# A change to a kernel

A Trainium2 kernel in raw Bass. Each change is traced through the code before it is run; then its result is given, and at the end why.

## The inputs

From the reference program:

~~~python
D_MODEL = 1024
BATCH = 1
SEQ = 512
DEPTH = 1
CHUNK = 64
QBLK = 128
ATT_HEADS = 16
ATT_HEAD_DIM = 64
ATT_WIDTH = ATT_HEADS * ATT_HEAD_DIM
POOL_WINDOWS = (2, 4, 8, 16)
POOL_GROUPS = len(POOL_WINDOWS)
POOL_WIDTH = D_MODEL
POOL_GROUP_DIM = POOL_WIDTH // POOL_GROUPS
SSM_EXPAND = 2
SSM_INNER = SSM_EXPAND * D_MODEL
SSM_HEAD_DIM = 64
SSM_HEADS = SSM_INNER // SSM_HEAD_DIM
SSM_GROUPS = 4
SSM_HEADS_PER_GROUP = SSM_HEADS // SSM_GROUPS
SSM_STATE = 128
SSM_CONV = 4
SSM_CONV_DIM = SSM_INNER + 2 * SSM_GROUPS * SSM_STATE
N_BRANCHES = 3
N_EXPERTS = 16
N_EXPERT_GROUPS = 4
EXPERTS_PER_GROUP = N_EXPERTS // N_EXPERT_GROUPS
TOP_K = 2
EXPERT_DFF = 512
MOE_BLOCK = 256
DEEPNORM_ALPHA = (2 * DEPTH) ** 0.25
DEEPNORM_BETA = (8 * DEPTH) ** -0.25
LN_EPS = 1e-5
RMS_EPS = 1e-6
IN_SPLITS = (ATT_WIDTH, ATT_WIDTH, ATT_WIDTH, ATT_HEADS, POOL_WIDTH,
             SSM_INNER, SSM_CONV_DIM, SSM_HEADS, N_BRANCHES * D_MODEL)
IN_WIDTH = sum(IN_SPLITS)
DEPTH_2 = 2
def setup_inputs(seed=0):
    out = dict(first_inputs(seed))
    for name, value in second_inputs(seed + 1).items():
        if name != "x":
            out[name + "_2"] = value
    return out
def setup_inputs(seed=0):
    import zlib
    import numpy as np
    out = dict(_drawn_inputs(seed))
    spreads = {}
    factors = {'b_forget': 44.68,
     'pool_scale': 3.384,
     'conv_b': 8.0,
     'd_skip': 6.687,
     'ssm_norm_w': 3.836,
     'b_ada': 2.943,
     'ln_ffn_b': 2.697,
     'mla_q_norm_2': 8.0,
     'mla_kv_norm_2': 8.0,
     'ssm_log_dt_2': 61.976,
     'ssm_a_re_2': 64.0,
     'ssm_a_im_2': 55.736,
     'ssm_b_re_2': 64.0,
     'ssm_b_im_2': 64.0,
     'ssm_c_re_2': 64.0,
     'ssm_c_im_2': 64.0,
     'ssm_b_glu_2': 64.0,
     'mlp_b1_2': 8.0,
     'mlp_b2_2': 6.092,
     'mod_mix_b_2': 8.0,
     'mod_ffn_b_2': 5.072,
     'ln_mix_b_2': 3.735,
     'ln_ffn_b_2': 3.889}
    for name, (base, spread) in spreads.items():
        noise = np.random.default_rng([zlib.crc32(name.encode()), seed]).standard_normal(out[name].shape)
        drawn = base * np.exp(spread * noise) if base else spread * noise
        out[name] = __import__('jax').numpy.asarray(drawn.astype(out[name].dtype))
    for name, factor in factors.items():
        out[name] = (out[name] * factor).astype(out[name].dtype)
    return out
~~~

## The kernel

This version passes the check below. Parts that the changes do not touch are left out, as marked.

~~~python
from contextlib import ExitStack, contextmanager
import math
import concourse.bass as bass
from concourse import mybir
F32 = mybir.dt.float32
I32 = mybir.dt.int32
F32R = mybir.dt.float32r
ALU = mybir.AluOpType
ACT = mybir.ActivationFunctionType
AX = mybir.AxisListType
P = 128
D = 1024
KD = D // P
T = 512
TB = T // P
STRIP = 512
FT = STRIP // P
HALF = STRIP // 2
HT = HALF // P
HEADS, HD = 16, 64
# ... lines 21 to 38 left out
NE, EG, DFF = 16, 4, 512
# ... lines 40 to 42 left out
NBLK = NE + SPILL + 1
# ... lines 44 to 72 left out
    at, places = 0, {}
    for name, rows in VECTORS:
        if at % P + rows > P:
            at += P - at % P
        places[name] = (at, rows)
# ... lines 78 to 80 left out
    def __init__(self, eng, sem, base=0):
        self.eng, self.sem, self.base, self.n = eng, sem, base, 0
# ... lines 83 to 94 left out
        self.nc, self.stack, self.ins = nc, stack, ins
# ... lines 96 to 105 left out
        self.ps = stack.enter_context(nc.psum_tensor("banks", [P, 8, 512], F32))
    def sb(self, name, shape, dt=F32, stack=None):
        row = 4 * math.prod(shape[1:])
        return (stack or self.stack).enter_context(self.nc.sbuf_tensor(name, shape, dt, align_bytes=ALIGN if row >= ALIGN else 32))
# ... lines 110 to 123 left out
    places, groups = vector_places()
    k.places = places
    k.ident = k.sb("ident", [P, P])
    k.ones = k.sb("ones", [P, P])
    k.future_mask = k.sb("future_mask", [P, P])
    k.past_cap = k.sb("past_cap", [P, P])
    k.cols = k.sb("cols", [P, groups * P])
    k.eps_ln = k.sb("eps_ln", [P, 1])
    k.eps_rms = k.sb("eps_rms", [P, 1])
    k.silu_c = k.sb("silu_c", [P, 2, KD])
    k.mod = k.sb("mod", [P, 48 + 4 * 24])
    k.x = k.sb("x", [P, KD, T])
    k.rows = k.nc.dram_tensor("expert_rows", (NBLK * P, D), F32, kind="Internal").ap()
# ... lines 137 to 145 left out
def opening_stage(k, plain, xt, xn, qkv):
    ps, places, w_in, w_ada = k.ps, k.places, k.ins["w_in"][0], k.ins["w_ada"][0]
    groups = vector_places()[1]
    rows_of = {"conv_w": "k (j p) -> (k j) p", "ssm_a_re_2": "(two j) s -> j two s", "ssm_a_im_2": "(two j) s -> j two s"}
    HK = KD // 2
    STRIPS, WHOLE = 4, 2
    ADDED = tuple(st for st in range(STRIPS) if st != WHOLE)
    QK, QS = 2, 4
    with k.stage("opening", "rows_zeroed", "first_rows", "rows_loaded", *(f"x_loaded{b}" for b in range(TB)), "pool_step", "consts_ready",
# ... lines 155 to 158 left out
        rows = sb("rows", [P, groups, P])
# ... lines 160 to 165 left out
        spare = plain.rearrange("p v k t -> p (v k t)")
        size = HK * STRIP
        def half_strip(n):
            if n < 3:
                return k.mod_w[n]
            if n < 7:
                return spare[:, (n - 3) * size:(n - 2) * size].rearrange("p (k n) -> p k n", k=HK)
            return last_half[:]
# ... lines 174 to 275 left out
        def _(act):
# ... lines 277 to 311 left out
            for c in range(KD):
                if c % 2 == 0:
                    if c >= QS:
                        act.wait_ge(s["h_low"], c - QS + 1)
                    act.activation(q[:, c % QS, :], xn[:, c, :], ACT.Identity, scale=k.mod[:, KD + c:KD + c + 1],
                                   bias=k.mod[:, c:c + 1]).then_inc(s["h_act"], 1)
# ... lines 318 to 328 left out
        def _(dve):
# ... lines 330 to 337 left out
            def matvec(n):
                st = ADDED[n]
# ... lines 340 to 351 left out
            def modulation():
                b, first, then = places["b_ada"][0], FT * WHOLE, FT * (WHOLE + 1)
                mod, bias = k.mod[:, 0:2 * KD], k.cols[:, b:b + 2 * KD]
                dve.wait_ge(s["whole_done"], 1)
                dve.tensor_tensor(mod[:, first:then], ps[:, 5, 0:FT], bias[:, first:then], ALU.add).then_inc(s["mod_step"], 1)
                dve.wait_ge(s["cols_summed"], len(ADDED))
                dve.tensor_tensor(mod[:, 0:first], ps[:, 6, 0:first], bias[:, 0:first], ALU.add).then_inc(s["mod_step"], 1)
                dve.tensor_tensor(mod[:, then:], ps[:, 6, first:first + FT], bias[:, then:], ALU.add).then_inc(s["mod_step"], 1)
                dve.wait_ge(s["mod_step"], 3)
                dve.tensor_scalar(k.mod[:, KD:2 * KD], k.mod[:, KD:2 * KD], 1.0, None, ALU.add).then_inc(s["mod_step"], 1)
            def low(n):
                dve.wait_ge(s["w_high"], n + 1)
                raw, w = (f_raw[:], f_parts) if n == 0 else (k.qkv_raw[:, 0, n - 1], qkv[:, n - 1])
                dve.tensor_tensor(w[:, 1], raw, w[:, 0].bitcast(F32), ALU.subtract).then_inc(s["w_low"], 1)
# ... lines 366 to 398 left out
    for j, first in enumerate((Q0, K0, V0)):
# ... lines 400 to 402 left out
def columns(w, first, n=STRIP):
    return w[:, bass.ds(first, n)].rearrange("(k p) n -> p k n", p=P)
class Halves:
    def __init__(self, k, stack):
        self.k = k
        self.raw_loaded = [stack.enter_context(k.nc.semaphore(f"half_loaded{slot}")) for slot in range(4)]
        self.high_done, self.low_done, self.half_used = (stack.enter_context(k.nc.semaphore(f"half_{x}")) for x in ("high", "low", "used"))
        w_in, o = k.ins["w_in"][0], D // HALF
        gate = lambda branch: [columns(w_in, GATE0 + branch * D + n * HALF, HALF) for n in range(o)]
        rows = lambda w, first: [columns(w[first:first + D, :], n * HALF, HALF) for n in range(o)]
        self.sources, self.first = [], {}
# ... lines 414 to 419 left out
    def place(self, name, stack):
        self.parts = self.k.sb(name, [P, 2, 2, KD, HALF], F32R, stack)
    def place_shared(self, name, stack):
        self.parts, plain = shared(self.k, name, [P, 2, 2, KD, HALF], stack)
        return plain
    def load(self, sp, n):
        if n >= 4:
            sp.wait_ge(self.low_done, n - 3)
        sp.dma_start(raw_half(self.k, n), self.sources[n]).then_inc(self.raw_loaded[n % 4], 16)
    def high(self, act, n):
        act.wait_ge(self.raw_loaded[n % 4], 16 * (n // 4 + 1))
        if n >= 2:
            act.wait_ge(self.half_used, n - 1)
        act.activation(self.parts[:, n % 2, 0], raw_half(self.k, n), ACT.Copy).then_inc(self.high_done, 1)
    def low(self, dve, n):
        dve.wait_ge(self.high_done, n + 1)
        dve.tensor_tensor(self.parts[:, n % 2, 1], raw_half(self.k, n), self.parts[:, n % 2, 0].bitcast(F32), ALU.subtract).then_inc(self.low_done, 1)
    def product(self, pe, n, f, x, out, final):
        pe.wait_ge(self.low_done, n + 1)
        for kk in range(KD):
# ... lines 440 to 456 left out
class SplitProducts:
    SEMS = ("raw_loaded0", "raw_loaded1", "raw_loaded2", "raw_loaded3", "high_done", "low_done", "half_used", "x_high", "x_low")
    PRIMED = ("low_done", "half_used")
    def __init__(self, k, s, sb, parts=None):
        self.k, self.s = k, s
        self.parts = sb("w_parts", [P, 2, 2, KD, HALF], F32R) if parts is None else parts
# ... lines 463 to 465 left out
    def load(self, sp, n, src, base=0):
        if n >= 4:
            sp.wait_ge(self.s["low_done"], 1 + base + n - 3)
        elif not isinstance(base, int):
            sp.wait_ge(self.s["low_done"], 1 + base)
        sp.dma_start(self.raw(n), src).then_inc(self.s[f"raw_loaded{n % 4}"], 16)
    def high(self, act, n, base=0, rounds=0):
# ... lines 473 to 479 left out
    def low(self, dve, n, base=0):
        s = self.s
        dve.wait_ge(s["high_done"], base + n + 1)
        dve.tensor_tensor(self.parts[:, n % 2, 1], self.raw(n), self.parts[:, n % 2, 0].bitcast(F32),
                          ALU.subtract).then_inc(s["low_done"], 1)
    def products(self, pe, n, x, outs, base=0, start=True, stop=True, arriving=False, arrived=0):
# ... lines 486 to 497 left out
    def __init__(self, k, block, s, sb, w, x=None, then=None, x_parts=None, ahead=None, parts=None):
# ... lines 499 to 513 left out
        def _(pe):
            for n in range(self.HALVES):
                self.products(pe, n, self.x_parts, [k.ps[:, n * HT + f, :] for f in range(HT)], arriving=(n == 0 and x is not None))
            if then:
                then(pe)
    def scalar(self, act, epilogue=None):
        for kk in range(KD):
# ... lines 521 to 530 left out
        for kk in range(KD):
# ... lines 532 to 542 left out
def scan_softmax(k, s, units, scores, p_tiles, pt_tiles, values, nmax, rsum, rinv):
    ps, n_units = k.ps, len(units)
    def tensor(pe, i):
        base = n_units * i
# ... lines 547 to 557 left out
        def weigh(n):
            rows, b = units[n]
# ... lines 560 to 576 left out
        base = n_units * i
# ... lines 578 to 598 left out
    def scalar(act, i):
        base = n_units * i
# ... lines 601 to 614 left out
        for n in range(n_units):
            if n + 1 < n_units:
                exponent(n + 1)
# ... lines 618 to 624 stand in the diff
    MOD_SLOTS, MOD_HALVES = 3, 6
    MOD_STRIPS, MOD_KD = MOD_HALVES // 2, KD // 2
    MOD_TILES = MOD_STRIPS * FT
    GROUP = 32
    mod_matrices = (k.ins["mod_mix_w_2"], k.ins["mod_ffn_w_2"])
# ... lines 630 to 636 stand in the diff
        qt, kt = sb("qt", [P, 2, T]), sb("kt", [P, 2, T])
        v = sb("v", [P, 2, TB, P])
        p_tiles, pt_tiles, vt = scratch[:, 0:4, :], scratch[:, 4:6, :], scratch[:, 6, :]
        f_rows = sb("f_rows", [P, 2, 2, T])
        dt = scratch[DT_ROW:GATED, 7, :]
        eye, mask = sb("eye", [P, P], F32R), sb("mask", [P, P], F32R)
# ... lines 643 to 659 stand in the diff
            sp.dma_start(bias[:], k.ins["b_forget"].rearrange("l h -> h l")).then_inc(s["bias_loaded"], 16)
            for j in range(MOD_SLOTS):
# ... lines 662 to 671 left out
            for i in range(pairs):
                for j in range(MOD_HALVES):
                    if i >= 1 and i + 1 < pairs and j == MOD_SLOTS:
                        sp.wait_ge(s["max_done"], UNITS * i)
                        load_forget(i + 1)
# ... lines 677 to 689 stand in the diff
        def _(pe):
            def project(i, j, first, last):
                bank = (4, 5, 7)[j] if i == 0 else 7
                if first == 0:
                    pe.wait_ge(s["w_low"], 3 * i + j + 1)
                    if i > 0 and j == 0:
                        pe.wait_ge(s["v_copied"], i)
# ... lines 697 to 702 left out
                if last == KD:
                    mm.then_inc(s["proj_done"], 1)
# ... lines 705 to 709 left out
            def scores(i, b):
# ... lines 711 to 713 left out
                for hh in range(2):
                    unit, rows = UNITS * i + 2 * b + hh, slice(hh * HD, (hh + 1) * HD)
# ... lines 716 to 733 left out
            def weigh(i, b):
                if b == 0:
                    pe.wait_ge(s["v_copied"], i + 1)
# ... lines 737 to 739 left out
                for kb in range(b + 1):
                    for hh in range(2):
                        rows = slice(hh * HD, (hh + 1) * HD)
# ... lines 743 to 745 left out
            def sum_mod(i):
                pe.wait_ge(s["mod_used"], MOD_HALVES * (i + 1))
                for half in range(2):
                    for st in range(MOD_STRIPS):
# ... lines 750 to 755 stand in the diff
                for half in range(2):
                    for f in range(HT):
                        mm = pe.transpose(ps[:, 4 + half, HALF + f * P:HALF + f * P + n], mod_rows[:, half, f * P:(f + 1) * P], k.ident[0:n, 0:n])
                mm.then_inc(s["mod_turned"], 1)
# ... lines 760 to 764 left out
            for i in range(pairs):
                for b in range(duals):
# ... lines 767 to 775 left out
                    if i > 0 and b == 1:
                        pe.wait_ge(s["mod_copied"], i)
# ... lines 778 to 789 stand in the diff
                act.wait_ge(k.qkv_loaded[i % 2], 48 * (i // 2 + 1))
                if i > 0:
                    act.wait_ge(s["proj_done"], 3 * (i - 1) + j + 1)
                act.activation(parts[:, j, 0], raw[:, i % 2, j], ACT.Copy).then_inc(s["w_high"], 1)
            def evict(i, j):
                act.wait_ge(s["proj_done"], 3 * i + j + 1)
# ... lines 796 to 798 left out
            def copy_values(i):
                act.wait_ge(s["v_turned"], i + 1)
                act.activation(v[:, i % 2], ps[:, 7, :].rearrange("p (b n) -> p b n", b=TB), ACT.Copy).then_inc(s["v_copied"], 1)
# ... lines 802 to 810 left out
            def copy_turned(i, b):
                for hh in range(2):
                    unit, n = UNITS * i + 2 * b + hh, (b + 1) * P
                    act.wait_ge(s["turned"], unit + 1)
                    if unit >= 2:
                        act.wait_ge(s["weighed"], (unit - 2) // 2 + 1)
# ... lines 817 to 823 stand in the diff
                at = 48 + 48 * (first // (3 * KD)) + 3 * KD * layer + first % (3 * KD)
                dst = k.mod[:, at:at + MOD_TILES].rearrange("p (st e f) -> p st e f", st=MOD_STRIPS, e=2)
                src = ps[:, 4:6, HALF:].rearrange("p e (f n) -> p e f n", f=HT)[:, :, :, 0:MOD_STRIPS * GROUP:GROUP]
                for e in range(2):
                    ins = act.activation(dst[:, :, e, :], src[:, e].rearrange("p f n -> p n f"), ACT.Copy)
                ins.then_inc(s["mod_copied"], 1)
# ... lines 830 to 834 left out
            act.activation(f_e, f_e, ACT.Exp).then_inc(s["forget_act"], 1)
            act.wait_ge(s["forget_act"], 1)
# ... lines 837 to 842 stand in the diff
            copy_values(0)
            exponent(0, 0)
            for i in range(pairs):
                for b in range(duals):
                    if b + 1 < duals:
# ... lines 848 to 851 left out
                    if i > 0 and b == 1:
                        copy_mod(i - 1)
                    copy_turned(i, b)
                    if i > 0 and b == 0:
                        copy_rows(i - 1)
                    if i + 1 < pairs and b < 3:
# ... lines 858 to 865 stand in the diff
                dve.wait_ge(s["w_high"], 3 * i + j + 1)
                dve.tensor_tensor(parts[:, j, 1], raw[:, i % 2, j], parts[:, j, 0].bitcast(F32), ALU.subtract).then_inc(s["w_low"], 1)
# ... lines 868 to 890 left out
            def copy_out(i):
                dve.wait_ge(s["weighed"], duals * (i + 1))
                dve.tensor_copy(o[:, i, :], ps[:, 6, :]).then_inc(s["o_copied"], 1)
            mod_step = Steps(dve, s["mod_step"])
            def matvec(i, first, last):
# ... lines 896 to 920 left out
            dve.tensor_tensor_scan(f_sum, ones, f_ln, 0.0, ALU.mult, ALU.add).then_inc(s["f_summed"], 1)
# ... lines 922 to 924 left out
            per = MOD_HALVES * MOD_KD // duals
            for i in range(pairs):
                for b in range(duals):
                    if b + 1 < duals:
                        row_max(i, b + 1)
                    elif i + 1 < pairs:
                        row_max(i + 1, 0)
                    normalise(i, b)
                    if i > 0 and b == 0:
# ... lines 934 to 950 stand in the diff
    tiles = [("conv", 0, c) for c in range(NC_SSM)]
    for i in range(G_SSM):
# ... lines 953 to 962 left out
        self.at = 0
# ... lines 964 to 966 left out
def load_ssm(k, sp, t):
    raw = k.w[:].rearrange("p s n -> p (s n)")[:, t % 4 * KD * P:(t % 4 + 1) * KD * P].rearrange("p (k n) -> p k n", k=KD)
    sp.dma_start(raw, columns(k.ins["w_in"][0], ssm_column(t), P)).then_inc(k.ssm_loaded[t % 4], 16)
def ssm_stage(k, ys, halves, plain):
    ps = k.ps
    H, NH = R_SSM, G_SSM * R_SSM
# ... lines 973 to 978 left out
    place = {at: t for t, at in enumerate(tiles)}
    base = halves.first["merge_ssm"]
# ... lines 981 to 993 left out
        at = (RAWS + 2) * KD * P
# ... lines 995 to 1002 left out
        parts = halves.parts[:, 1].rearrange("p v k n -> p (v k n)").rearrange("p (s v k n) -> p s v k n", s=SPLITS, v=2, k=KD)
# ... lines 1004 to 1014 left out
        at = NC * T + T + CONV
# ... lines 1016 to 1063 left out
        def _(pool):
            for side in u:
                pool.memset(side[:, 0:CONV - 1], 0.0).then_inc(s["pool_zeroed"], 1)
            pool.memset(causal[:], 1.0).then_inc(s["pool_zeroed"], 1)
            pool.wait_ge(s["pool_zeroed"], 3)
            pool.affine_select(out=causal[:], in_=causal[:], compare_op=ALU.is_ge, fill=0.0, base=0, pattern=[[1, P]],
                               channel_multiplier=-1).then_inc(s["pool_zeroed"], 1)
# ... lines 1071 to 1202 left out
            def high(t):
                if t < TILES:
                    act.wait_ge(k.ssm_loaded[t % RAWS], 16 * (t // RAWS + 1))
                    if t >= SPLITS:
                        act.wait_ge(s["tile_done"], t - SPLITS + 1)
                    act.activation(parts[:, t % SPLITS, 0], raw[:, t % RAWS], ACT.Copy).then_inc(s["w_high"], 1)
# ... lines 1209 to 1325 left out
            def low(t):
                if t < TILES:
                    dve.wait_ge(s["w_high"], t + 1)
                    dve.tensor_tensor(parts[:, t % SPLITS, 1], raw[:, t % RAWS], parts[:, t % SPLITS, 0].bitcast(F32),
                                      ALU.subtract).then_inc(s["w_low"], 1)
# ... lines 1331 to 1480 left out
class LaterStrips:
# ... lines 1482 to 1486 left out
    def load(self, sp, n):
        s, HK = self.s, self.HK
        if n >= 2:
            sp.wait_ge(s["ada_used"], n - 1)
        src = columns(self.w[n % 2 * HK * P:(n % 2 + 1) * HK * P, :], (ADA_FIRST + n // 2) * STRIP)
        sp.dma_start(self.ring[:, n % 2], src).then_inc(s[f"ada_loaded{n % 2}"], 16)
    def matvec(self, dve, st):
# ... lines 1494 to 1498 left out
        for kk in range(KD):
# ... lines 1500 to 1511 left out
    def sums(self, pe, half):
# ... lines 1513 to 1515 left out
        for st in range(n):
# ... lines 1517 to 1520 left out
    def copy(self, act, half):
        s, n = self.s, ADA_STRIPS // 2 * FT
        act.wait_ge(s["ada_summed"], half + 1)
        at = ADA_FIRST * FT + n * half
        act.activation(self.k.mod[:, at:at + n], self.k.ps[:, (KD - 1, 0)[half], 0:n], ACT.Copy).then_inc(s["ada_copied"], 1)
    def bias(self, pool):
        s, k = self.s, self.k
        at, n = ADA_FIRST * FT, ADA_STRIPS * FT
        b = k.places["b_ada"][0] + at
        pool.wait_ge(s["ada_copied"], 2)
        pool.tensor_tensor(k.mod[:, at:at + n], k.mod[:, at:at + n], k.cols[:, b:b + n], ALU.add).then_inc(s["mod_step"], 1)
        pool.wait_ge(s["mod_step"], 1)
        pool.tensor_scalar(k.mod[:, 4 * KD:5 * KD], k.mod[:, 4 * KD:5 * KD], 1.0, None, ALU.add).then_inc(s["mod_step"], 1)
def merge_stage(k, name, branch, halves, x, kt, merged):
    ps = k.ps
    PER = D // HALF
    phases = 1 + kt // KD
    N = PER * phases
    base = halves.first[name]
    last = branch == 2
# ... lines 1541 to 1547 stand in the diff
            dt_room = sb("dt_room", [NH, 4, T])
            dt, acs, e, t1 = (dt_room[:, n, :] for n in range(4))
            t2, ones = (merged[0:NH, KD - 1 - n, :] for n in range(2))
        parts = k.hp if last else sb("x_parts", [P, 2, KD, T], F32R)
# ... lines 1552 to 1554 left out
        def _(sp):
# ... lines 1556 to 1561 left out
            else:
                sp.dma_start(dt, k.dt_raw).then_inc(s["dt_loaded"], 16)
# ... lines 1564 to 1576 left out
            else:
# ... lines 1578 to 1580 left out
                sp.wait_ge(s["dt_out"], 32)
        @block.tensor
        def _(pe):
            for n in range(done, N):
                phase = n // PER
                if last and n == 2 * PER - 1:
                    pe.wait_ge(s["gate_ready"], KD)
                    ada.sums(pe, 0)
                    pe.wait_ge(s["ada_copied"], 1)
# ... lines 1590 to 1594 left out
            if last:
                pe.wait_ge(s["vec_step"], 2 * HT)
                ada.sums(pe, 1)
        @block.scalar
        def _(act):
            def high(phase):
# ... lines 1601 to 1607 stand in the diff
                turn = n % PER == PER - 1 and n + 1 < N and (last or n >= PER)
                if turn:
# ... lines 1610 to 1619 left out
                if not last and n == 0:
                    act.wait_ge(k.small_loaded, 32)
                    act.activation(k.a_log[:], k.a_log[:], ACT.Exp).then_inc(s["dt_act"], 1)
                    act.wait_ge(s["dt_step"], 3)
                    act.activation(e, e, ACT.Exp).then_inc(s["dt_act"], 1)
                if not last and n == 1:
                    act.wait_ge(s["dt_step"], 4)
                    act.activation(t2, t1, ACT.Ln).then_inc(s["dt_act"], 1)
# ... lines 1628 to 1630 left out
        def _(dve):
            step = Steps(dve, s["vec_step"])
            def low(phase):
                for kk in range(KD):
                    dve.wait_ge(s["x_high"], KD * (phase - 1) + kk + 1)
                    dve.tensor_tensor(parts[:, 1, kk], x[:, (phase - 1) * KD + kk, :], parts[:, 0, kk].bitcast(F32),
                                      ALU.subtract).then_inc(s["x_low"], 1)
            dt_step = Steps(dve, s["dt_step"])
            def time_steps(n):
# ... lines 1640 to 1645 left out
                elif n == 1:
                    dve.wait_ge(s["dt_act"], 2)
                    dt_step(dve.tensor_scalar(t1, e, 1.0, None, ALU.add))
                elif n == 2:
                    dve.wait_ge(s["dt_act"], 3)
# ... lines 1651 to 1654 left out
                elif n == 3:
# ... lines 1656 to 1658 left out
                    dt_step(dve.scalar_tensor_tensor(out=dt, in0=dt, scalar=0.0, in1=t2, op0=ALU.max, op1=ALU.add))
                    dt_step(dve.tensor_scalar(t1, dt, k.a_log[:], -1.0, ALU.mult, ALU.mult))
                elif n == 4:
                    for c in range(TB):
                        mine = slice(c * P, (c + 1) * P)
# ... lines 1664 to 1670 stand in the diff
                if n % PER == PER - 1 and n + 1 < N and (last or n >= PER):
                    low(n // PER + 1)
                if n + 2 <= N and n + 2 > done:
                    halves.low(dve, base + n + 2)
                if n >= N - PER:
                    dve.wait_ge(halves.half_used, base + n + 1)
                    for c in tiles(n):
                        if branch == 0:
                            step(dve.tensor_tensor(merged[:, c, :], gate[:, c, :], ps[:, c, :], ALU.mult))
                        else:
                            step(dve.tensor_tensor(gate[:, c, :], gate[:, c, :], ps[:, c, :], ALU.mult))
                            step(dve.tensor_tensor(merged[:, c, :], merged[:, c, :], gate[:, c, :], ALU.add))
                if last and n in STRIP_AT:
# ... lines 1684 to 1693 stand in the diff
    gk, N = KD // groups, 2 * PER
    base = halves.first["pool"]
# ... lines 1696 to 1807 left out
def residual_stage(k, name, halves, x, x_parts, alpha, gate, mod_rows, first, router):
    ps = k.ps
    base, N = halves.first[name], D // HALF
    norm_sems = [f"norm_{x}" for x in TokenNorm.SEMS]
    with k.stage(name, "x_high", "x_low", "x_scaled", "seventh_done", "evicted", "rows_stored", "router_loaded", "wide_ready", *norm_sems) as (block, s, sb):
        sq, sums = sb("sq", [P, 2, T]), sb("sums", [P, 2, T])
# ... lines 1814 to 1816 left out
        def _(sp):
            k.clear(sp)
            for j in range(3):
                sp.dma_start(mod_rows[j:j + 1, :].rearrange("o (c p) -> p (o c)", p=P), k.mod[:, first + j * KD:first + (j + 1) * KD],
                             allow_slow_non_contiguous=True).then_inc(s["rows_stored"], 16)
            router.load(sp, s["router_loaded"])
            sp.wait_ge(s["rows_stored"], 48)
        @block.gpsimd
        def _(pool):
            router.widen(pool, first, s["router_loaded"], s["wide_ready"])
# ... lines 1827 to 1898 left out
class Router:
# ... lines 1900 to 1902 left out
        at = (k.nc.sbuf_top - self.ROOM) // ALIGN * ALIGN
        self.wide = k.nc.alloc_sbuf_tensor_at("router_wide", [P, KD, WIDE], F32, offset=at)
        self.br = k.nc.alloc_sbuf_tensor_at("router_b", [P, NE], F32, offset=at + 4 * KD * WIDE)
    def load(self, sp, loaded):
        sp.dma_start(self.wide[:, :, SHIFT:SHIFT + NE], self.k.ins["w_router"].rearrange("(k p) n -> p k n", p=P)).then_inc(loaded, 16)
        sp.dma_start(self.br[:], self.k.ins["b_router"].rearrange("(o n) -> o n", o=1).to_broadcast([P, NE])).then_inc(loaded, 16)
    def widen(self, pool, shift, loaded, done):
        k, at = self.k, self.k.places["ln_mix_b"][0]
# ... lines 1911 to 1913 left out
        for first, col in ((0, shift + KD), (SHIFT, shift)):
# ... lines 1915 to 1918 left out
class Experts:
# ... lines 1920 to 1926 left out
        self.parts, self.plain = shared(k, "expert_parts", [P, 2 * EH, KE * STRIP], stack)
        self.rows = k.rows.rearrange("(p n) d -> p n d", p=P)
# ... lines 1929 to 1945 left out
    def load(self, sp, n, h, e=None):
# ... lines 1947 to 1957 left out
    def high(self, act, n, h):
        act.wait_ge(self.raw_loaded[h], 16 * (n + 1))
        if n and h < 4:
            act.wait_ge(self.up_used, 4 * (n - 1) + h + 1)
        elif n:
            act.wait_ge(self.down_used, 2 * (n - 1) + h - 3)
        act.activation(self.high_part(h), self.raw(h), ACT.Copy).then_inc(self.high_done, 1)
    def low(self, dve, n, h):
        dve.wait_ge(self.high_done, self.done[n, h])
        dve.tensor_tensor(self.low_part(h), self.raw(h), self.high_part(h).bitcast(F32), ALU.subtract).then_inc(self.low_done, 1)
    def products(self, pe, n, h, out, x, first, start, stop):
        pe.wait_ge(self.low_done, self.done[n, h])
        for kk in range(KE):
# ... lines 1971 to 1975 left out
    ps = k.ps
# ... lines 1977 to 1993 left out
        xt = m.plain[:, 4:6].rearrange("p h n -> p (h n)").rearrange("p (b d) -> p b d", b=TB)
# ... lines 1995 to 2003 left out
        ones = sb("one_each", [P, NE])
        cnt, over, end, late = (sb(n, [P, NE]) for n in ("cnt", "over", "end", "late"))
        passed_by, pos, q, slot, low, cmp = (sb(n, [P, TB, NE]) for n in ("passed_by", "pos", "q", "slot", "low", "cmp"))
# ... lines 2007 to 2265 left out
    xt = m.plain[:, 4:6].rearrange("p h n -> p (h n)").rearrange("p (b d) -> p b d", b=TB)
    return xt, m.plain[:, 6, 0:D]
def experts_stage(k, m, mod_rows):
    ps = k.ps
# ... lines 2270 to 2276 left out
        xt, xt_plain = shared(k, "expert_xt", [P, 2, KD, P], tiles)
# ... lines 2278 to 2418 left out
            def copy_rows(n):
                act.wait_ge(s["spill_x_turned"], 1 + n + 1)
                act.wait_ge(s["up_done"], 1 + n)
                act.activation(xt_plain[:, 0, 0:4, :], ps[:, 0, :].rearrange("p (c n) -> p c n", c=4), ACT.Copy).then_inc(s["spill_x_copied"], 1)
# ... lines 2423 to 2474 left out
            def copy_rows(n):
                dve.wait_ge(s["spill_x_turned"], 1 + n + 1)
                dve.wait_ge(s["up_done"], 1 + n)
                dve.tensor_copy(xt_plain[:, 0, 4:8, :], ps[:, 1, :].rearrange("p (c n) -> p c n", c=4)).then_inc(s["spill_x_copied"], 1)
# ... lines 2479 to 2493 left out
    ps = k.ps
    with k.stage("combine", "first_scaled", "added", "vec_step", "mean_ready", "squared", "log_done", "root_done", "normed", "turned",
                 "x_ready") as (block, s, sb):
        rows = [m.plain[:, 2 * j:2 * j + 2].rearrange("p h n -> p (h n)").rearrange("p (b d) -> p b d", b=TB) for j in range(2)]
        xt, gate = combine_room(m)
# ... lines 2499 to 2501 left out
        def _(sp):
            k.clear(sp)
            sp.wait_ge(m.y_gathered[TB - 1], 32)
            latent(sp)
        @block.gpsimd
        def _(pool):
            for b in range(TB):
                for j in range(2):
                    pool.indirect_dma_start(rows[j][:, b, :], None, k.rows,
                                            bass.IndirectOffsetOnAxis(ap=m.slots[j][:, b:b + 1], axis=0)).then_inc(m.y_gathered[b], 16)
# ... lines 2512 to 2531 left out
        def _(pe):
            for b in range(TB):
                pe.wait_ge(s["normed"], b + 1)
                for c in range(KD):
                    mm = pe.transpose(ps[:, c, b * P:(b + 1) * P], rows[0][:, b, c * P:(c + 1) * P], k.ident[:])
                    if b == TB - 1:
                        mm.then_inc(s["turned"], 1)
# ... lines 2539 to 2579 left out
def latent_stage(k, loads, cq, ckv, k_pe, cos, sin):
    ps = k.ps
    half = ROPE // 2
    with k.stage("latent", "freq_ready", "pos_loaded", "h_ready", "pos_ready", "angle_done", "vec_step", "sin_done", "proj_done", "sq_done", "ms_done", "log_done",
# ... lines 2584 to 2591 left out
        NORMS = ((QL, 0, 2, "mla_q_norm_2"), (KVL, 2, 1, "mla_kv_norm_2"))
        @block.sync
        def _(sp):
            k.clear(sp)
            sp.dma_start(pos_i[:], k.ins["positions_2"]).then_inc(s["pos_loaded"], 16)
        @block.gpsimd
        def _(pool):
            for j in range(ROPE):
                pool.memset(freq[:, j:j + 1], ROPE_THETA ** (-2.0 * (j % half) / ROPE)).then_inc(s["freq_ready"], 1)
# ... lines 2601 to 2667 left out
def rotate(step, dve, out, src, raw, swapped, cos, sin, scale, last=None):
    half = ROPE // 2
# ... lines 2670 to 2682 left out
        self.k, self.s, self.ps = k, s, k.ps
# ... lines 2684 to 2693 left out
    ps = k.ps
    scale = 1.0 / math.sqrt(NOPE + ROPE)
# ... lines 2696 to 2700 left out
        last = u.LAST
# ... lines 2702 to 2878 left out
H_SCALE, H_SHIFT, X_SCALE, X_SHIFT, N_SCALE, N_SHIFT, O_SCALE, O_SHIFT, ROOM = range(9)
# ... lines 2880 to 2893 left out
        s, ones = self.s, self.k.ones[:]
        pe.wait_ge(s["d_added"], KD - 3)
        pe.matmul(self.mean, ones, self.d_sum, start=True, stop=False)
        pe.wait_ge(s["q_added"], KD - 3)
        pe.matmul(self.var, ones, self.q_sum, start=True, stop=False)
# ... lines 2899 to 2915 left out
        act.activation(self.q_sum, self.mean, ACT.Square, scale=1.0 / D).then_inc(s["spread"], 1)
# ... lines 2917 to 2919 left out
        act.activation(self.rstd, self.rstd, ACT.Ln, bias=self.k.eps_ln[:]).then_inc(s["log_done"], 1)
        act.wait_ge(s["log_done"], 1)
        act.activation(self.rstd, self.rstd, ACT.Exp, scale=-0.5).then_inc(s["root_done"], 1)
# ... lines 2923 to 2934 left out
        before = self.x[:, 0, :] if c == 1 else self.d_sum
# ... lines 2936 to 2941 left out
        before = self.sq[:, 0, :] if c == 1 else self.q_sum
# ... lines 2943 to 2972 left out
def tail_stage(k, layer, w_mix, x_parts, big, divided, out=None, ahead=None, beside=None):
    ps, w1, w2 = k.ps, k.ins["mlp_w1_2"][layer], k.ins["mlp_w2_2"][layer]
    mix, ffn, last = 48 + 24 * layer, 96 + 24 * layer, out is not None
    STEPS, RES = 2, KD // HT
    HK = K2 // STEPS
# ... lines 2978 to 3126 left out
            def high(n):
                act.wait_ge(k.raw_loaded[n % 4], 16 * (loads[n % 4] + n // 4 + 1))
                if n >= 2 and n != EXTRA:
                    act.wait_ge(s["tile_done"], tiles_to(n - 3 if n in (EXTRA + 1, EXTRA + 2) else n - 2))
                act.activation(w_part(n, 0), raw_half(k, n), ACT.Copy).then_inc(s["high_done"], 1)
# ... lines 3132 to 3230 left out
            def low(n):
                dve.wait_ge(s["high_done"], n + 1)
                dve.tensor_tensor(w_part(n, 1), raw_half(k, n), w_part(n, 0).bitcast(F32), ALU.subtract).then_inc(s["low_done"], 1)
# ... lines 3234 to 3501 left out
    def place(self, s, sb):
        self.s = s
        self.c = sb("c", [P, 2, S5_TILES, GC])
# ... lines 3505 to 3608 left out
        def _(pool):
            pool.memset(tab.k_t[:], 0.0).then_inc(s["zeroed"], 1)
            pool.wait_ge(s["b_turned"], 8)
            for n in range(2):
                pool.memset(x[n][:, :, :, 0:1], 0.0).then_inc(s["x_zeroed"], 1)
            pool.wait_ge(s["k_stored"], 16)
            pool.memset(x[2][:, :, :, 0:1], 0.0).then_inc(s["x_zeroed"], 1)
# ... lines 3616 to 3753 left out
            def high(b):
                act.wait_ge(s["copied"], 4 * b + 4)
                for c in of(b):
                    act.activation(g_parts[:, 0, c], g[:, c, :], ACT.Copy).then_inc(s["g_high"], 1)
# ... lines 3758 to 3839 left out
            def low(b):
                for i, c in enumerate(of(b)):
                    dve.wait_ge(s["g_high"], 2 * b + i + 1)
                    dve.tensor_tensor(g_parts[:, 1, c], g[:, c, :], g_parts[:, 0, c].bitcast(F32), ALU.subtract).then_inc(s["g_low"], 1)
# ... lines 3844 to 3936 left out
class S5Input:
    HK = KD // 2
# ... lines 3939 to 3945 left out
    def load(self, sp, n):
        w = self.k.ins["ssm_w_in_2"][0]
        rows, cols = slice(n % 2 * self.HK * P, (n % 2 + 1) * self.HK * P), slice(n // 2 * STRIP, (n // 2 + 1) * STRIP)
        sp.dma_start(self.raw(n), w[rows, cols].rearrange("(k p) n -> p k n", p=P)).then_inc(self.k.raw_loaded[n], 16)
    def high(self, act, n, done):
        act.wait_ge(self.k.raw_loaded[n], 16 * (self.k.raw_base[n] + 1))
        act.activation(self.half_of(n, 0), self.raw(n), ACT.Copy).then_inc(done, 1)
    def low(self, dve, n, done):
        dve.tensor_tensor(self.half_of(n, 1), self.raw(n), self.half_of(n, 0).bitcast(F32), ALU.subtract).then_inc(done, 1)
def s5_in_stage(k, u, source, tab, resp):
    ps = k.ps
    HK, LOADS = source.HK, source.LOADS
# ... lines 3958 to 3961 left out
        def _(sp):
            k.clear(sp)
            resp.load(sp)
        @block.gpsimd
        def _(pool):
            resp.zero(pool)
# ... lines 3968 to 3993 left out
        def _(dve):
            for n in range(2, LOADS):
                dve.wait_ge(s["high_done"], n - 1)
                source.low(dve, n, s["low_done"])
            dve.wait_ge(s["low_done"], 2)
            resp.vector(dve, tab)
        for slot in range(LOADS):
            k.raw_base[slot] += 1
def shared(k, name, shape, stack=None):
    at = -(-k.nc.sbuf_base // ALIGN) * ALIGN
    parts = k.sb(name, shape, F32R, stack)
    plain = k.nc.alloc_sbuf_tensor_at(name + "_plain", shape, F32, offset=at)
    return parts[:], plain[:]
def second_block(k, out, loads):
# ... lines 4008 to 4018 left out
    parts, plain = shared(k, "late_parts", [P, 2, 2, KD, HALF])
    late = [plain[:, n].rearrange("p v k n -> p (v k n)") for n in range(2)]
# ... lines 4021 to 4033 left out
def build(nc, ins, out):
    with ExitStack() as stack:
# ... lines 4036 to 4039 left out
        with ExitStack() as strips:
# ... lines 4041 to 4044 left out
            after, size = 2 * 3 * KD * P, KD // 2 * STRIP
# ... lines 4046 to 4048 left out
            mod_rows = nc.dram_tensor("mod_rows", (3, D), F32, kind="Internal").ap()
            with ExitStack() as mix:
                k.hp, plain = shared(k, "h_parts", [P, 2, KD, T], mix)
                k.dt_bias, k.a_log = (k.sb(name, [G_SSM * R_SSM, 1], stack=mix) for name in ("dt_bias", "a_log"))
                k.d_col = k.sb("d_col", [P, KI], stack=mix)
# ... lines 4054 to 4065 stand in the diff
                    ys_parts, ys = shared(k, "ys", [P, 2, KD, T], branch)
                    ys = ys.rearrange("p v k t -> p (v k) t")
                    halves_plain = halves.place_shared("ssm_parts", branch)
# ... lines 4069 to 4101 left out
~~~

## The check

Each version is built for the chip and then run in the instruction-level simulator with its race detector on. The run must end, and the outputs must be finite and agree with the reference within bounds. A version can fail by a data race, a semaphore race, a deadlock, NaN or inf, wrong values, a read of memory that it has not written, or a refusal by the build. The simulator fills memory that was never written with NaN and refuses most reads of bytes that still belong to an earlier tile.

## Change 1, to the kernel above

~~~diff
--- before.py
+++ after.py
@@ -618,7 +618,7 @@
             copy_turned(n)
     return tensor, vector, scalar
 SOFTMAX = ("scores_done", "exp_done", "probs_done", "turned", "turned_copied", "weighed", "max_done", "soft_step", "o_copied")
-def attention_stage(k, o, scratch, parts, halves):
+def attention_stage(k, o, scratch, parts, halves, spare):
     ps, w_in = k.ps, k.ins["w_in"][0]
     pairs, duals = HEADS // 2, TB
     UNITS = 2 * duals
@@ -630,7 +630,7 @@
     with k.stage("attention", "bias_loaded", "forget_step", "forget_act", "w_high", "w_low", "proj_done", "proj_copied", "v_turned", "v_copied",
                  "f_summed", "f_stored", "dt_copied", "dt_stored", "f_loaded0", "f_loaded1", "mask_ready", "scores_done", "max_done", "exp_done", "inv_done", "probs_done", "turned", "turned_copied",
                  "weighed", "o_copied", "mod_loaded0", "mod_loaded1", "mod_loaded2", "mod_step", "mod_used", "mod_summed",
-                 "mod_rows_copied", "mod_turned", "mod_copied", "mod_out", primed=("w_high", "w_low") * 3 + ("proj_done",)) as (block, s, sb):
+                 "mod_rows_copied", "mod_turned", "mod_copied", "late_loaded0", "late_loaded1", "late_loaded2", "late_used", "silu_wide", primed=("w_high", "w_low") * 3 + ("proj_done",)) as (block, s, sb):
         raw, mod_w = k.qkv_raw, k.mod_w
         bias = sb("bias", [HEADS, 1])
         f_v, f_e, f_ln, ones, f_sum = (scratch[0:HEADS, j, :] for j in (0, 1, 2, 3, 7))
@@ -643,17 +643,23 @@
         nmax, rsum, rinv = sb("nmax", [P, UNITS]), sb("rsum", [P, UNITS]), sb("rinv", [P, UNITS])
         mod_sum = sb("mod_sum", [P, 2, MOD_STRIPS, STRIP])
         mod_rows = sb("mod_rows", [MOD_STRIPS * GROUP, 2, HALF])
+        silu_wide = sb("silu_wide", [P, KD, GROUP])
+        late = [m.rearrange("p (k n) -> p k n", k=MOD_KD) for m in (spare, k.w[:, 0, KD // 2 * STRIP:], k.w[:, 1, 0:KD // 2 * STRIP])]
+        final = pairs - 1
         @block.sync
         def _(sp):
             k.clear(sp)
             def load_mod(m):
                 i, j = m // MOD_HALVES, m % MOD_HALVES
-                layer, strip_no = i // (pairs // 2), i % (pairs // 2) * MOD_STRIPS + j // 2
-                rows = slice(j % 2 * MOD_KD * P, (j % 2 + 1) * MOD_KD * P)
-                w = mod_matrices[strip_no // (3 * D // STRIP)][layer][rows, :]
+                st, half = (j, 0) if i == final else (j // 2, j % 2)
                 if m >= MOD_SLOTS:
                     sp.wait_ge(s["mod_used"], m - MOD_SLOTS + 1)
-                sp.dma_start(mod_w[m % MOD_SLOTS], columns(w, strip_no % (3 * D // STRIP) * STRIP)).then_inc(s[f"mod_loaded{m % MOD_SLOTS}"], 16)
+                sp.dma_start(mod_w[m % MOD_SLOTS], half_strip(i, st, half)).then_inc(s[f"mod_loaded{m % MOD_SLOTS}"], 16)
+            def half_strip(i, st, half):
+                layer, strip_no = i // (pairs // 2), i % (pairs // 2) * MOD_STRIPS + st
+                rows = slice(half * MOD_KD * P, (half + 1) * MOD_KD * P)
+                w = mod_matrices[strip_no // (3 * D // STRIP)][layer][rows, :]
+                return columns(w, strip_no % (3 * D // STRIP) * STRIP)
             def load_forget(i):
                 src = k.forget_store[2 * i:2 * i + 2, :].rearrange("(o h) t -> o h t", o=1).to_broadcast([P, 2, T])
                 sp.dma_start(f_rows[:, i % 2], src).then_inc(s[f"f_loaded{i % 2}"], 16)
@@ -677,13 +683,18 @@
                     if j == (MOD_SLOTS if i == 0 else 0) and i + 2 < pairs:
                         sp.wait_ge(s["w_low"], 3 * (i + 1))
                         load_qkv(k, sp, i + 2)
-                    if i == pairs - 1 and j == 0:
+                    if i == final - 1 and j == 0:
                         sp.wait_ge(s["w_low"], 3 * pairs)
-                        for n in range(3):
-                            halves.load(sp, n)
-                    if MOD_HALVES * i + j >= MOD_SLOTS:
+                        halves.load(sp, 0)
+                    if i == final - 1 and j >= MOD_SLOTS:
+                        st = j - MOD_SLOTS
+                        sp.dma_start(late[st], half_strip(final, st, 1)).then_inc(s[f"late_loaded{st}"], 16)
+                    if MOD_SLOTS <= MOD_HALVES * i + j < MOD_HALVES * final + MOD_SLOTS:
                         load_mod(MOD_HALVES * i + j)
-            sp.wait_ge(s["mod_used"], MOD_HALVES * pairs - 2)
+            sp.wait_ge(s["late_used"], 1)
+            halves.load(sp, 1)
+            halves.load(sp, 2)
+            sp.wait_ge(s["mod_summed"], pairs)
             halves.load(sp, 3)
             sp.wait_ge(s["dt_stored"], 16)
         @block.tensor
@@ -750,6 +761,17 @@
                         mm = pe.matmul(ps[st * GROUP:(st + 1) * GROUP, 4 + half, HALF:], k.ones[:, 0:GROUP],
                                        mod_sum[:, i % 2, st, half * HALF:(half + 1) * HALF], start=True, stop=True)
                 mm.then_inc(s["mod_summed"], 1)
+            def sum_late(half):
+                for kk in range(MOD_KD):
+                    for st in range(MOD_STRIPS):
+                        if kk == 0 and half == 1:
+                            pe.wait_ge(s[f"late_loaded{st}"], 16)
+                        elif kk == 0:
+                            pe.wait_ge(s[f"mod_loaded{st}"], 16 * (MOD_HALVES * final // MOD_SLOTS + 1))
+                        w = late[st] if half == 1 else mod_w[st]
+                        mm = pe.matmul(ps[st * GROUP:(st + 1) * GROUP, 7, :], silu_wide[:, half * MOD_KD + kk, :], w[:, kk, :],
+                                       start=(half == 1 and kk == 0), stop=(half == 0 and kk == MOD_KD - 1))
+                mm.then_inc(s["late_used" if half == 1 else "mod_summed"], 1)
             def turn_mod(i):
                 pe.wait_ge(s["mod_rows_copied"], i + 1)
                 n = MOD_STRIPS * GROUP
@@ -778,12 +800,17 @@
                     turn(i, b)
                     if i + 1 < pairs and b < 3:
                         project(i + 1, b, KD // 2, KD)
+                    if i == final and b == 0:
+                        pe.wait_ge(s["v_copied"], pairs)
+                        pe.wait_ge(s["silu_wide"], KD)
+                        sum_late(1)
+                    elif i == final and b == 2:
+                        sum_late(0)
                     weigh(i, b)
                     if i > 0 and b == 0:
                         turn_mod(i - 1)
             pe.wait_ge(s["turned_copied"], UNITS * pairs)
-            sum_mod(pairs - 1)
-            turn_mod(pairs - 1)
+            turn_mod(final)
         @block.scalar
         def _(act):
             def high(i, j):
@@ -817,7 +844,8 @@
                     act.activation(pt_tiles[:, hh, 0:n], ps[:, 4 + hh, 0:n], ACT.Copy).then_inc(s["turned_copied"], 1)
             def copy_rows(i):
                 act.wait_ge(s["mod_summed"], i + 1)
-                act.activation(mod_rows[:], ps[0:MOD_STRIPS * GROUP, 4:6, HALF:], ACT.Copy).then_inc(s["mod_rows_copied"], 1)
+                sums = ps[0:MOD_STRIPS * GROUP, 4:6, HALF:] if i < final else ps[0:MOD_STRIPS * GROUP, 7, :].rearrange("p (e n) -> p e n", e=2)
+                act.activation(mod_rows[:], sums, ACT.Copy).then_inc(s["mod_rows_copied"], 1)
             def copy_mod(i):
                 act.wait_ge(s["mod_turned"], i + 1)
                 layer, first = i // (pairs // 2), i % (pairs // 2) * MOD_TILES
@@ -837,6 +865,8 @@
             act.activation(f_ln, f_e, ACT.Ln, bias=1.0).then_inc(s["forget_act"], 1)
             evict(0, 0)
             high(1, 0)
+            for kk in range(KD):
+                act.activation(silu_wide[:, kk, :], k.ones[:, 0:GROUP], ACT.Copy, scale=k.silu_c[:, 1, kk:kk + 1]).then_inc(s["silu_wide"], 1)
             for j in range(1, 3):
                 evict(0, j)
                 high(1, j)
@@ -858,8 +888,12 @@
                         evict(i + 1, b)
                         if i + 2 < pairs:
                             high(i + 2, b)
-            copy_rows(pairs - 1)
-            copy_mod(pairs - 1)
+                    if i == final - 1 and b == duals - 1:
+                        act.wait_ge(s["proj_done"], 3 * pairs)
+                        halves.high(act, 0)
+                    if i == final and b == 2:
+                        copy_rows(final)
+            copy_mod(final)
         @block.vector
         def _(dve):
             def low(i, j):
@@ -934,17 +968,11 @@
                         copy_out(i - 1)
                     if i + 2 < pairs and b >= 1:
                         low(i + 2, b - 1)
-                    matvec(i, per * b, per * (b + 1))
-            copy_out(pairs - 1)
-        @block.gpsimd
-        def _(pool):
-            pool.wait_ge(s["mod_copied"], pairs)
-            for j, bias in enumerate(("mod_mix_b_2", "mod_ffn_b_2")):
-                at, b = 48 + 48 * j, k.places[bias][0]
-                pool.tensor_tensor(k.mod[:, at:at + 48], k.mod[:, at:at + 48], k.cols[:, b:b + 48], ALU.add).then_inc(s["mod_out"], 1)
-            pool.wait_ge(s["mod_out"], 2)
-            for first in range(48 + KD, 48 + 96, 3 * KD):
-                pool.tensor_scalar(k.mod[:, first:first + 2 * KD], k.mod[:, first:first + 2 * KD], 1.0, None, ALU.add).then_inc(s["mod_out"], 1)
+                    if i < final:
+                        matvec(i, per * b, per * (b + 1))
+                    elif b == 0:
+                        halves.low(dve, 0)
+            copy_out(final)
 SSM_PER = 2 + 2 * KG
 NC_SSM = 2 + KG
 def ssm_tiles():
@@ -1541,7 +1569,7 @@
     STRIP_AT = (1, 3, 4, 5, 6, 8, 9, 10)
     done = 2 if last else 0
     with k.stage(name, "x_high", "x_low", "gate_ready", "vec_step", "x_back", "ada_loaded0", "ada_loaded1", "ada_step", "ada_used", "ada_summed",
-                 "ada_copied", "mod_step", "dt_loaded", "dt_step", "dt_act", "dt_summed", "dt_out") as (block, s, sb):
+                 "ada_copied", "mod_step", "mod_out", "dt_loaded", "dt_step", "dt_act", "dt_summed", "dt_out") as (block, s, sb):
         ada = LaterStrips(k, s, sb) if last else None
         if not last:
             NH = G_SSM * R_SSM
@@ -1601,7 +1629,6 @@
                 for kk in range(KD):
                     act.activation(parts[:, 0, kk], x[:, (phase - 1) * KD + kk, :], ACT.Copy).then_inc(s["x_high"], 1)
             if not last:
-                halves.high(act, base)
                 halves.high(act, base + 1)
                 high(1)
             for n in range(N):
@@ -1664,7 +1691,6 @@
                         ins = dve.tensor_tensor_scan(acs[:, mine], ones[:, mine], t1[:, mine], 0.0, ALU.mult, ALU.add)
                     ins.then_inc(s["dt_summed"], 1)
             if not last:
-                halves.low(dve, base)
                 halves.low(dve, base + 1)
                 low(1)
             for n in range(N):
@@ -1684,10 +1710,17 @@
                     ada.matvec(dve, STRIP_AT.index(n))
                 if not last:
                     time_steps(n)
-        if last:
-            @block.gpsimd
-            def _(pool):
+        @block.gpsimd
+        def _(pool):
+            if last:
                 ada.bias(pool)
+            else:
+                for j, bias in enumerate(("mod_mix_b_2", "mod_ffn_b_2")):
+                    at, b = 48 + 48 * j, k.places[bias][0]
+                    pool.tensor_tensor(k.mod[:, at:at + 48], k.mod[:, at:at + 48], k.cols[:, b:b + 48], ALU.add).then_inc(s["mod_out"], 1)
+                pool.wait_ge(s["mod_out"], 2)
+                for first in range(48 + KD, 48 + 96, 3 * KD):
+                    pool.tensor_scalar(k.mod[:, first:first + 2 * KD], k.mod[:, first:first + 2 * KD], 1.0, None, ALU.add).then_inc(s["mod_out"], 1)
 def pool_stage(k, halves, pooled, merged):
     ps = k.ps
     PER, groups = D // HALF, len(POOL_WINDOWS)
@@ -4054,12 +4087,12 @@
                 merged = k.sb("merged", [P, KD, T], stack=mix)
                 with ExitStack() as branch:
                     o = k.sb("attended", [P, KD, T], stack=branch)
-                    with ExitStack() as front:
-                        qkv = k.sb("qkv_parts", [P, 3, 2, KD, P], F32R, stack=front)
-                        xt = merged[:].rearrange("p k t -> p (k t)").rearrange("p (b d) -> p b d", b=TB)
-                        opening_stage(k, plain, xt, o, qkv)
-                        attention_stage(k, o, merged, qkv, halves)
-                    halves.place("front_parts", branch)
+                    front_plain = halves.place_shared("front_parts", branch)
+                    size = 3 * 2 * KD * P
+                    qkv = halves.parts.rearrange("p s w k n -> p (s w k n)")[:, 0:size].rearrange("p (j w k n) -> p j w k n", j=3, w=2, k=KD)
+                    xt = merged[:].rearrange("p k t -> p (k t)").rearrange("p (b d) -> p b d", b=TB)
+                    opening_stage(k, plain, xt, o, qkv)
+                    attention_stage(k, o, merged, qkv, halves, front_plain.rearrange("p s w k n -> p (s w k n)")[:, size:])
                     merge_stage(k, "merge_att", 0, halves, o, KD, merged)
                     pool_stage(k, halves, o, merged)
                 with ExitStack() as branch:
~~~

### Trace

1. Hunks in order.
- Signature gains `spare`. The semaphore list drops `mod_out` and adds `late_loaded0..2`, `late_used`, `silu_wide`.
- New tensor `silu_wide` [P,8,32]. `late` is three 2048-word views: `spare` and two in `k.w`.
- sp: `load_mod` is split through `half_strip`, the last pair loads only m=42..44, late DMAs are added, and half loads move.
- pe: `sum_late` into bank 7; `sum_mod(pairs - 1)` is gone.
- act: `copy_rows` picks bank 7 for the last pair, the wide silu is built, and `halves.high(act, 0)` moves here.
- dve: no `matvec` in the last pair; `halves.low(dve, 0)` moves here.
- The bias additions on `k.mod` move from attention's pool to merge's pool, with `mod_out` listed there.
- build: `front_parts` is allocated before opening, and `qkv` becomes its first 6144 words.

2. Layout. `halves.parts` is 2·2·8·256 = 8192 words. `size` = 3·2·8·128 = 6144, so `spare` is words 6144..8191: 2048 = 4·512, which fits `"p (k n)"` with k=4. Slot 0 high is words 0..2047 (qkv j=0), slot 0 low is 2048..4095 (qkv j=1), and `spare` is slot 1 low. `shared` gives F32R and F32 views at one offset, and `late[0]` is written and read through the F32 one.

3. `raw_half` and the shape of `k.w` are left out. Four raw slots of 2048 words, `after` = 2·3·KD·P = 6144 and `size` = 2048 suggest that qkv_raw covers quarters 0..2 and mod_w[0] is quarter 3. The old waits agree: halves 0..2 waited for `w_low`, half 3 for `mod_used` 46. `late[1]` and `late[2]` are then quarters 1 and 2.

4. Is the late DMA into quarters 1 and 2 early? At i=6, j=0 sp waits `w_low` ≥ 24. DVE issues `low(7, 0..2)` at i=5, b=1..3, and each low follows its high, so both readers of qkv_raw are finished. Can that wait hang? By then sp has issued m up to 35, everything DVE's i=5 `matvec` needs, and `low(7,2)` precedes the last of it. No m=36 is required. No cycle.

5. Counts of the last strips. m=42 waits `mod_used` ≥ 40 and m=44 waits 42, which is 6·7, the total after pair 6. The bound `< 45` stops there. Slot 0 has received m=0,3,..,42, that is 15 loads; `16 * (42 // 3 + 1)` = 240 = 15·16. Slots 1 and 2 agree. st=j, half=0 for these; the late ones take half=1. Together they cover six halves.

6. Bank 7. `sum_late(1)` at i=7, b=0 follows `v_copied` ≥ 8, so the last value transpose has been evicted, and the earlier projections with it, since the value transpose depends on them. No project runs for pair 8. Does anything else clear the group before b=2? Printed uses are turned tiles in 4 and 5 and weighing in 6; the score banks are in left-out lines. The starts at kk=0 hit partitions 0, 32 and 64. The Trainium skill (PSUM) says a first matmul clears the bank only on the quadrants it writes, so three starts do not clear each other. The b=2 half accumulates with start false. The 512 fp32 columns fill one bank exactly.

7. Operands: stationary [128,32] F32, moving [128,512] F32, output 32 rows. `silu_wide` holds ones times `silu_c[:, 1, kk]`, a [P,1] scale on ACT, eight increments, and pe waits KD=8. The sum over k of silu·w is what ones times `mod_sum` gave. Which row of `silu_c` the old `matvec` used is left out; index 1 suits the second block.

8. `copy_rows(7)` waits `mod_summed` ≥ 8: seven `sum_mod`, then `sum_late(0)`. Its source [96,2,256] matches `mod_rows`. Could it overwrite rows that `turn_mod(6)` still reads? That transpose is issued on pe at b=0, before `sum_late(0)` at b=2; the skill's TensorE page has matmuls complete in program order, so the count covers it. ACT waits there at the end of b=2, after `copy_turned(7,2)`; pe needs only `turn(7,2)` and loaded weights to reach the increment. No circle.

9. `turn_mod(7)` writes columns 256.. of banks 4 and 5, which `turn(7,3)` also fills. The wait `turned_copied` ≥ 64 stands before it, so both reads are over. `copy_mod(final)` then waits `mod_turned` 8.

10. Does `halves.high(act, 0)` overwrite qkv j=0 too soon? It waits `proj_done` ≥ 24, the last projection at i=6, b=2, already past on pe. Its raw half came at sp's i=6, j=0. `halves.low(dve, 0)` waits `high_done` ≥ 1 and so inherits that order before writing qkv j=1. Merge then begins at base+1 for both; with base 0 the counts are neither doubled nor short.

11. Later loads. `late_used` ≥ 1 comes on the last matmul over quarters 1 and 2, then halves 1 and 2 overwrite them. `mod_summed` ≥ 8 covers mod_w[0], then half 3. Merge's load of half 4 waits `low_done` 1, already legitimate since high 0 and low 0 have both read quarter 0.

12. The removed pool block took its `mod_copied` ≥ 8 wait with it. ACT's last `copy_mod` must now be ordered before merge's pool by the stage end alone. `copy_out(final)` on DVE, whose `o` merge's ACT reads in `high(1)`, likewise has no printed in-stage wait. The stage code is left out and the Trainium skill does not say. Within merge, `mod_out` ≥ 2 separates additions from the +1. The non-last branch contains `k.a_log` exponentiated in place, so it is a single call, branch 0; no printed merge line reads columns 48..143 then.

13. Space. Attention grows by 8 KiB for the wider parts and 1 KiB for `silu_wide`. Its printed tensors come to about 36 KiB; merge holds the same 32 KiB parts plus `x_parts` 32 and `dt_room` 8, which is more, and fitted. Opening's total is left out.

14. Weighing: no fault is met in the printed lines. The riskiest access is the group in bank 7 held open from b=0 to b=2, closed by `pe.wait_ge(s["v_copied"], pairs)` and the absence of any printed writer of bank 7 in the last pair. Remaining doubt lies in opening's room, the stage-end order and the `silu_c` index. The forecast is a pass.

Verdict before the run: it passes the check (chance of passing: 82 in 100).

### Result

The version passed the check. It also gave the right result on a Trainium2 chip.

## Why change 1 passed

A near version deadlocked:

~~~text
DeadlockException: Deadlock detected!
simulate(): machine quiescent with 45 timeline(s) still parked — deadlock:
  core 0 I-2148: parked on SemWait { wait: SyncWait { sync_type: semaphore, id: 190, ant_name: Some("attention_turned_copied"), wait_mode: sem_ge_imm, wait_value: Some(58), wait_reg: None }, receive_overhead_ns: 29 }
[cut]
~~~

From that version to this one:

~~~diff
--- before.py
+++ after.py
@@ -890,5 +890,5 @@
                             high(i + 2, b)
                     if i == final - 1 and b == duals - 1:
-                        act.wait_ge(s["proj_done"], 1 + 3 * pairs)
+                        act.wait_ge(s["proj_done"], 3 * pairs)
                         halves.high(act, 0)
                     if i == final and b == 2:
~~~

The rule comes from the code: a `wait_ge` value must be one that increments not queued behind the wait will reach.

Each pair finishes three projections, and `mm.then_inc(s["proj_done"], 1)` fires when `last == KD`. Eight pairs therefore end at 24 = `3 * pairs`. The stage also lists `proj_done` once in `primed`, and what that does is left out; the hang at 25 shows that it does not add to the 24, so it likely stands for pair 0's first projection. The last increment belongs to `project(7, 2, KD // 2, KD)`, which PE issues at i=6, b=2. ACT's new wait stands at i=6, b=3, after `evict(7, 2)` has already needed 24. It is met at once, and `halves.high(act, 0)` then writes over the qkv weights that PE has finished reading.

The near version waited for `1 + 3 * pairs` = 25. No 25th increment comes, so ACT stops there. By then `copy_turned(6, 3)` has brought `turned_copied` to 56. The next increments, for units 56 and 57, would come from `copy_turned(7, 0)` behind the stopped wait.

The message shows I-2148 parked on `attention_turned_copied` >= 58, which is that pair's value. The parked instruction is likely PE before the products of `weigh(7, 0)`; its wait is in left-out lines and ACT's own entry is cut. The same hang on a chip is not run. Both values are fixed in the program, so a chip would stop too.

The trace in hindsight. The forecast was right. Step 10 decided it: it put the wait at 24 and the last projection at i=6, b=2, "already past on pe", which is the count the near version missed by one. It did not spell out that 25 would stop ACT.

Recounted: 8192 − 6144 = 2048 words, 15 loads giving 240, `mod_used` 42, `turned_copied` 64, and 36 KiB of attention tensors.

Steps 3, 6, 7, 10, 12 and 13 leaned in part on left-out lines: the shape of `k.w`, score banks, the `silu_c` row, base 0, the stage end, opening's room. The pass settles opening's room, the `silu_c` row and, for the simulator, the stage-end order; the chip run shows only a right result.

To carry over. When work is moved to an earlier point behind a new semaphore wait, count every increment that can reach that semaphore, and check that the last one needed is issued without anything queued behind the wait.
